# A change to a kernel

A Trainium2 kernel in Tile. Each change is traced through the code before it is run; then its result is given, and at the end why.

## The inputs

From the reference program:

~~~python
D_MODEL = 2048
BATCH = 1
SEQ = 256
DEPTH = 1
DEC_BATCH = 8
DEC_SEQ = 1
PAST_LEN = 2048
PAGE_SIZE = 128
A_CHUNK = 128
A_GROUP_DIM = 128
A_GROUPS = D_MODEL // A_GROUP_DIM
D_A = A_GROUPS * A_GROUP_DIM
B_HEADS = 16
B_HEAD_DIM = 128
D_B = B_HEADS * B_HEAD_DIM
CONV_W = 4
DELTA_CHUNK = 64
D_FF = 4 * D_MODEL
D_IN = 2 * D_A + 4 * D_B + 2 * B_HEADS + 2 * D_MODEL
ALPHA = (2.0 * DEPTH) ** 0.25
BETA_INIT = (8.0 * DEPTH) ** -0.25
LN_EPS = 1e-5
RMS_EPS = 1e-6
kernel_name = "hybrid_gmlp_gated_deltanet_deepnorm_step"
_first_inputs = setup_inputs
_narrow_inputs = setup_inputs
~~~

The reference program's inputs, by name, type and shape:

~~~text
x_prompt: float32 [1, 256, 2048]
x_sample: float32 [8, 1, 2048]
state_conv: float32 [1, 8, 3, 6144]
state_ssm: float32 [1, 8, 16, 128, 128]
w_in: float32 [1, 2048, 16416]
w_s: float32 [1, 16, 128, 128]
b_s: float32 [1, 16, 128]
ln_v_g: float32 [1, 2048]
ln_v_b: float32 [1, 2048]
w_conv: float32 [1, 4, 6144]
a_log: float32 [1, 16]
dt_bias: float32 [1, 16]
w_onorm: float32 [1, 128]
w_proj_a: float32 [1, 2048, 2048]
w_proj_b: float32 [1, 2048, 2048]
w_o: float32 [1, 2048, 2048]
ln1_g: float32 [1, 2048]
ln1_b: float32 [1, 2048]
w_up: float32 [1, 2048, 8192]
w_down: float32 [1, 8192, 2048]
ln2_g: float32 [1, 2048]
ln2_b: float32 [1, 2048]
~~~

## The kernel

This version passes the check below. Parts that the changes do not touch are left out, as marked.

~~~python
from contextlib import ExitStack
import concourse.bass as bass
import concourse.tile as tile
from concourse import mybir
from concourse._compat import with_exitstack
F32 = mybir.dt.float32
F32R = mybir.dt.float32r
AF = mybir.ActivationFunctionType
ALU = mybir.AluOpType
PSUM = bass.MemoryType.PSUM
DRAM = bass.MemoryType.DRAM
P = 128
DM = 2048
KT = 16
TP = 256
TS = 8
T = TP + TS
H = 16
HG = 4
NG = 4
ALPHA = 2.0 ** 0.25
LN_EPS = 1e-5
RMS_EPS = 1e-6
FF_Q = 4
ORDER = "g0 g1 va g2 ga g3 gb u z pa pb wo"
FS_STEP = 1300.0
NUP = 15
NPE = 5
NPOOL = 3
ONV = (5, 10, 14, 15)
START = (("w", 0, 4), ("x", 0, 4), ("w", 4, 8), ("x", 4, 8), ("x", 8, 12), ("b", 1), ("x", 12, 16), ("b", 2), ("b", 3))
LANES = "fdnms"
QB = 5
DB = 6
PSM = 2
PSA = 5
SB = 4
SK = 4
SMB = 4
CVB = 2
RAW = 4
LEAD = 4
BIGB = 6
EB = 8
A_TABLE = 1300.0
V_AHEAD = 3600.0
A_AHEAD = 3000.0
SLACK = 300.0
DMA_LAG = 1700.0
C_CONV = 0
C_LVG = 192
C_LVB = 208
C_L1G = 224
C_L1B = 240
C_L2G = 256
C_L2B = 272
C_ON = 288
NCOL = 289
def stream_plan():
    plan = [("ba", 0)]
    def group(g):
        return [(s, 4 * g + j) for s in ("q", "k", "v") for j in range(HG)]
    for part in ORDER.split():
        kind, _, cut = part.partition(":")
        if kind[0] == "g" and kind[1].isdigit():
            plan += group(int(kind[1]))
        else:
            lo, hi = (int(c) for c in cut.split("-")) if cut else (0, 16)
            plan += [(kind, m) for m in range(lo, hi)]
    for qq in range(FF_Q):
        plan += [("up" if 16 * qq + m >= NUP else "up0", 16 * qq + m) for m in range(16)]
        plan += [("dn%d" % qq, m) for m in range(16)]
    return plan
@with_exitstack
def hybrid_step(ctx: ExitStack, tc: tile.TileContext, I, O):
    nc = tc.nc
    V, S, G_, PE = nc.vector, nc.scalar, nc.gpsimd, nc.tensor
    plan = stream_plan()
    NB = len(plan)
    NH = 2 * NB
    const = ctx.enter_context(tc.tile_pool(name="const", bufs=1))
    bigp = ctx.enter_context(tc.tile_pool(name="big", bufs=BIGB))
    rawp = ctx.enter_context(tc.tile_pool(name="raw", bufs=RAW))
    whp = ctx.enter_context(tc.tile_pool(name="whp", bufs=LEAD + 1))
    wlp = ctx.enter_context(tc.tile_pool(name="wlp", bufs=LEAD))
    ep = ctx.enter_context(tc.tile_pool(name="e", bufs=EB))
    smp = ctx.enter_context(tc.tile_pool(name="sm", bufs=SMB))
    cvp = ctx.enter_context(tc.tile_pool(name="cv", bufs=CVB))
    psm = ctx.enter_context(tc.tile_pool(name="psm", bufs=PSM, space=PSUM))
    psa = ctx.enter_context(tc.tile_pool(name="psa", bufs=PSA, space=PSUM))
    pss = ctx.enter_context(tc.tile_pool(name="pss", bufs=1, space=PSUM))
    pools = {}
    early = ctx.enter_context(ExitStack())
    pools["d"] = early.enter_context(tc.tile_pool(name="dq", bufs=DB))
    pools["q"] = early.enter_context(tc.tile_pool(name="q", bufs=QB))
    pools["s"] = early.enter_context(tc.tile_pool(name="sp", bufs=2))
    dram = ctx.enter_context(tc.tile_pool(name="dram", bufs=1, space=DRAM))
    uid = [0]
    def nm(s):
        uid[0] += 1
        return "%s_%d" % (s, uid[0])
    def big(name, shape=(P, KT, T), dt=F32):
        return bigp.tile(list(shape), dt, tag="big", name=nm(name))
    def qt(name, shape, dt=F32):
        return pools["q"].tile(list(shape), dt, tag="q", name=nm(name))
    def dt_(name, shape):
        return pools["d"].tile(list(shape), F32, tag="d", name=nm(name))
    def spt(name, shape, dt=F32):
        return pools["s"].tile(list(shape), dt, tag=name, name=nm(name))
    def sm(name, shape, dt=F32):
        return smp.tile(list(shape), dt, tag="sm", name=nm(name))
    def et(name, shape=(P, T), dt=F32):
        return ep.tile(list(shape), dt, tag="e", name=nm(name))
    banks = [0]
    def axf(n=1):
        banks[0] -= n
    def ax(shape):
        banks[0] += 1
        return psa.tile(list(shape), F32, tag="ax", name=nm("ax"))
    def st_tile():
        return pss.tile([P, T], F32, tag="st", name=nm("st"))
    clk = {"p": 0.0, "v": 0.0, "a": 0.0, "y": 0.0, "g": 0.0, "d": 0.0}
    rdy = {}
    cur = [{"t": 0.0}]
    def free(ap):
        n = 1
        for x in ap.shape[1:]:
            n *= x
        return n
    def est(e, cost, out, ins, after=0.0):
        t = max(clk[e], after)
        for x in ins:
            if not isinstance(x, float):
                t = max(t, rdy.get(x.tensor.name, 0.0))
        clk[e] = t + cost
        f = clk[e] + 60.0
        rdy[out.tensor.name] = f
        cur[0]["t"] = max(cur[0]["t"], f)
    def dma(q, out, in_, track=True, after=0.0, ready=None, key=None):
        t = max(clk[q], after, rdy.get(in_.tensor.name, 0.0) if ready is None else ready)
        clk[q] = t + (1050.0 if q == "g" else 60.0)
        n = max(out.shape[0] * free(out), in_.shape[0] * free(in_))
        clk["d"] = max(clk["d"], t + 1300.0) + 4.0 * n / 360.0
        f = clk["d"] + (700.0 if out.tensor.name.startswith("raw") else DMA_LAG)
        rdy[key or out.tensor.name] = f
        if track and not out.tensor.name.startswith("out_"):
            cur[0]["t"] = max(cur[0]["t"], f)
        (G_ if q == "g" else nc.sync).dma_start(out=out, in_=in_)
    table = [None]
    TABLED = (AF.Silu, AF.Gelu, AF.Exp, AF.Sqrt, AF.Sigmoid)
    def act_cost(out, func, plain):
        c = 95 + 0.85 * free(out) + (0 if plain else 140)
        if func in TABLED and func != table[0]:
            table[0] = func
            c += A_TABLE
        return c
    def act(out, in_, func, scale=1.0, bias=None, after=0.0):
        plain = isinstance(scale, float) and bias is None
        est("a", act_cost(out, func, plain), out, [in_], after)
        if bias is None:
            S.activation(out=out, in_=in_, func=func, scale=scale)
        else:
            S.activation(out=out, in_=in_, func=func, scale=scale, bias=bias)
    def act_sum(out, in_, func, total):
        est("a", act_cost(out, func, True) + 60.0, out, [in_])
        rdy[total.tensor.name] = rdy[out.tensor.name]
        S.activation(out=out, in_=in_, func=func, accum_out=total)
    def scp(out, in_):
        est("a", act_cost(out, AF.Copy, True), out, [in_])
        S.copy(out=out, in_=in_)
    def vcp(out, in_):
        est("v", 70 + 0.52 * free(out), out, [in_])
        V.tensor_copy(out=out, in_=in_)
    def tt(out, a, b, op, after=0.0):
        est("v", 70 + 1.04 * free(out), out, [a, b], after)
        V.tensor_tensor(out=out, in0=a, in1=b, op=op)
    def ts(out, a, s1, s2, op0, op1=None):
        est("v", 70 + 1.04 * free(out), out, [a])
        if op1 is None:
            V.tensor_scalar(out=out, in0=a, scalar1=s1, scalar2=None, op0=op0)
        else:
            V.tensor_scalar(out=out, in0=a, scalar1=s1, scalar2=s2, op0=op0, op1=op1)
    def stt(out, a, s, b, op0, op1):
        est("v", 130 + 1.04 * free(out), out, [a, b])
        V.scalar_tensor_tensor(out=out, in0=a, scalar=s, in1=b, op0=op0, op1=op1)
    def recip(out, in_):
        est("v", 6.5 * free(out), out, [in_])
        V.reciprocal(out=out, in_=in_)
    def mm(out, lhsT, rhs, start, stop):
        n = free(rhs)
        est("p", max(n * (1.67 if rhs.dtype == F32 else 0.42), 214 if rhs.dtype == F32 else 107), out, [lhsT, rhs])
        PE.matmul(out=out, lhsT=lhsT, rhs=rhs, start=start, stop=stop)
    def tr(out, in_, idt):
        est("p", 109, out, [in_])
        PE.transpose(out, in_, idt)
    def bc_mid(ap, n):
        p, t = ap.shape
        return ap.unsqueeze(1).to_broadcast([p, n, t])
    def rsqrt(out, a, shape, scale=1.0):
        for _ in rsqrt_steps(out, a, shape, scale):
            pass
# ... lines 202 to 215 left out
    cst = const.tile([P, P], F32, name="cst")
    ident = cst
    cols = const.tile([P, NCOL], F32, name="cols")
    ones = const.tile([P, P], F32, name="ones")
    selz = const.tile([P, 255], F32R, name="selz")
    sc8 = const.tile([8, 1], F32, name="sc8")
    rows2 = const.tile([48, 2], F32, name="rows2")
    COL = const.tile([P, 2, 48], F32, name="COL")
    EGC = const.tile([P, 2, H], F32, name="EGC")
    NEG = const.tile([P, 2, H], F32, name="NEG")
    NP = const.tile([P, 6, P], F32, name="NP")
    TI = const.tile([P, 4, P], F32, name="TI")
    KDC = const.tile([P, 2, H], F32, name="KDC")
    EGL = const.tile([P, 2, H], F32, name="EGL")
    QKV = const.tile([P, 3, H, TS], F32, name="QKV")
    QKP = const.tile([P, 3, P], F32, name="QKP")
    ACC = const.tile([P, 2, P], F32, name="ACC")
    ebt = const.tile([P, 6], F32, name="ebt")
    VS = QKV[:, 2]
    MSV = const.tile([P, KT, TS], F32, name="MSV")
    w00 = const.tile([P, H], F32, name="w00")
    bs0 = const.tile([P, H], F32, name="bs0")
    wcv = cols[:, 0:192].rearrange("p (s h t) -> p s h t", s=3, h=16)
    def col(base, m):
        return cols[:, base + m:base + m + 1]
    d_gc = dram.tile([H, T], F32, name="d_gc")
    d_eg = dram.tile([H, T], F32, name="d_eg")
    d_bt = dram.tile([H, T], F32, name="d_bt")
    d_r = dram.tile([NG, 8, T], F32, name="d_r")
    d_n = dram.tile([NG, 2, 4, HG, 32, 32], F32, name="d_n")
    d_t = dram.tile([NG, 2, 4, HG, 8, 4, 32], F32, name="d_t")
    d_p = dram.tile([NG, 2, P, HG, P], F32, name="d_p")
    d_es = dram.tile([2, H * TS], F32, name="d_es")
    d_o = dram.tile([H, P, TP], F32, name="d_o")
    d_ya = dram.tile([KT, P, T], F32, name="d_ya")
    d_sga = dram.tile([KT, P, T], F32, name="d_sga")
    d_sg = dram.tile([KT, P, T], F32, name="d_sg")
    d_z = dram.tile([KT, P, T], F32, name="d_z")
    d_mac = dram.tile([KT, P, T], F32, name="d_mac")
    raw, whi, wlo = {}, {}, {}
    def dma_w(j):
        if j >= NH:
            return
        b, h = divmod(j, 2)
        raw[j] = rawp.tile([P, 8, P], F32, tag="raw", name="raw%d" % j)
        dma("y", out=raw[j], in_=I["wt"][b, :, 8 * h:8 * h + 8, :], after=lo_end.get(j - RAW, 0.0))
    def hi_w(j):
        if j >= NH:
            return
        whi[j] = whp.tile([P, 8, P], F32R, tag="hi", name="hi%d" % j)
        act(whi[j], raw[j], AF.Copy, after=pe_end.get(j - LEAD - 1, 0.0))
    def lo_w(j):
        if j >= NH:
            return
        wlo[j] = wlp.tile([P, 8, P], F32R, tag="lo", name="lo%d" % j)
        tt(wlo[j], raw.pop(j), whi[j].bitcast(F32), ALU.subtract, after=pe_end.get(j - LEAD, 0.0))
        lo_end[j] = clk["v"]
    rhs = {}
    ps_of = {}
    pe_end, lo_end = {}, {}
    def mms(j):
        b, h = divmod(j, 2)
        kind = plan[b][0]
        xh, xl = rhs[kind]
        if h == 0:
            ps_of[b] = psm.tile([P, T + 2], F32, tag="mm", name="mm%d" % b)
        ps = ps_of[b][:, 0:xh.shape[2]]
        hi, lo = whi.pop(j), wlo.pop(j)
        est("p", 24 * 113.0, ps, [hi, lo])
        pe_end[j] = clk["p"]
        for kk in range(8):
            k = 8 * h + kk
            PE.matmul(out=ps, lhsT=hi[:, kk, :], rhs=xh[:, k, :], start=(k == 0), stop=False)
            PE.matmul(out=ps, lhsT=hi[:, kk, :], rhs=xl[:, k, :], start=False, stop=False)
            PE.matmul(out=ps, lhsT=lo[:, kk, :], rhs=xh[:, k, :], start=False, stop=(k == 15))
    lanes = {k: [] for k in LANES}
    done = set()
    slot = [0]
    evacs = []
    main = cur[0]
    def advance(lane):
        while lane:
            name, gen, st = lane[0]
            cur[0] = st
            try:
                st["need"] = next(gen)
                cur[0] = main
                return st["need"]
            except StopIteration:
                cur[0] = main
                lane.pop(0)
                done.add(name)
    def free_now():
        return clk["v"] <= clk["p"] + V_AHEAD and clk["a"] <= clk["p"] + A_AHEAD
    def has_banks(lane, keep):
        need = lane[0][2]["need"]
        return not isinstance(need, int) or banks[0] + need <= PSA - keep
    def step(keep):
        for lane in lanes.values():
            n = 0
            while lane and n < 8 and free_now() and lane[0][2]["t"] <= clk["p"] - SLACK and has_banks(lane, keep):
                n += 1
                if advance(lane) == "wait":
                    break
    def require(name):
        while name not in done:
            own = [ln for ln in lanes.values() if any(c[0] == name for c in ln)]
            if own and has_banks(own[0], 0) and advance(own[0]) != "wait":
                continue
            if not any(lanes.values()):
                raise RuntimeError("no chain " + name)
            for lane in lanes.values():
                if lane and lane not in own and has_banks(lane, 0):
                    advance(lane)
    def run_evacs():
        for gen in list(evacs):
            if next(gen, done) is done:
                evacs.remove(gen)
    def queue(lane, name, gen):
        lanes[lane].append((name, gen, {"t": 0.0, "need": 0}))
    def wait_for(*names):
        while not all(n in done for n in names):
            yield "wait"
    ten = {}
    def split2(hi, lo, src):
        act(hi, src, AF.Copy)
        tt(lo, src, hi.bitcast(F32), ALU.subtract)
    def ba_chain(ps):
        RW = qt("RW", (48, T))
        V.memset(RW[0:32, :], 0.0)
        act(RW[0:16, :], ps[0:16, :], AF.Sigmoid)
        sl = slice(32, 48)
        nx = qt("nx", (48, T))
        dt = rows2[sl, 1:2]
        rl = qt("rl", (48, T))
        act(rl[sl, :], ps[sl, :], AF.Relu, bias=dt)
        act(nx[sl, :], ps[sl, :], AF.Abs, bias=dt)
        dma("g", out=d_bt, in_=RW[0:16, :])
        yield
        z = qt("z", (48, T))
        ea = rows2[sl, 0:1]
        act(z[sl, :], nx[sl, :], AF.Exp, scale=-1.0)
        act(ea, ea, AF.Exp)
        t = qt("t", (48, T))
# ... lines 360 to 377 left out
        yield
        V.tensor_tensor_scan(out=RW[sl, :], data0=t[sl, :], data1=rl[sl, :], initial=0.0, op0=ALU.mult, op1=ALU.add)
        act(z[sl, :], RW[sl, :], AF.Exp)
        dma("g", out=d_gc, in_=RW[sl, :])
        dma("g", out=d_eg, in_=z[sl, :])
        yield 1
        pc = ax([P, 2, 48])
        for c in range(2):
            tr(pc[:, c, :], RW[0:48, c * P:(c + 1) * P], ident[0:48, 0:48])
        for i, src in enumerate((z[sl, TP:T], RW[0:16, TP:T])):
            dma("g", out=d_es[i].rearrange("(h b) -> h b", b=TS), in_=src)
        yield
        for i in range(2):
# ... lines 391 to 441 left out
        def flush():
            for ps, c, i in pend:
                act(ten["vtok"][i][:, c], ps, AF.Copy)
                axf()
            pend.clear()
# ... lines 447 to 470 left out
    def flat(G, b0, shape):
        v = G[:, b0:b0 + 4, :].rearrange("p a t -> p (a t)")[:, 0:1024]
        return v.rearrange("p (c h d) -> p c h d", c=2, h=HG)
    def vsam(G):
        v = G[:, 8:12, :].rearrange("p a t -> p (a t)")[:, 1024:1056]
        return v.rearrange("p (h b) -> p h b", h=HG)
    def norm_chain(g):
        G = ten["G%d" % g]
        h0 = HG * g
        hs = slice(h0, h0 + HG)
        X = G[:, 12:16, :]
# ... lines 482 to 488 left out
        def wv(t):
            return wcv[:, :, hs, t].unsqueeze(3).to_broadcast([P, 3, HG, TS])
# ... lines 491 to 502 left out
        for i in range(6):
# ... lines 504 to 522 left out
            yield
        a = et("a", (8, T))
        ts(a, st[0:8, :], RMS_EPS, None, ALU.add)
        r = et("r", (8, T))
        yield from rsqrt_steps(r, a, (8, T), scale=sc8)
        dma("g", out=d_r[g], in_=r)
        yield
# ... lines 530 to 535 left out
        dma("y", out=X, in_=d_r[g, 0:4, :].partition_broadcast(P))
        scp(out=QKV[:, 1, hs, :], in_=G[:, 4:8, TP:T])
        yield
        yield
        tt(G[:, 0:4, :], G[:, 0:4, :], X, ALU.mult)
        yield
        scp(out=QKV[:, 0, hs, :], in_=G[:, 0:4, TP:T])
        scp(out=QKV[:, 2, hs, :], in_=vsam(G))
        yield
    def delta_chain(g):
        yield from wait_for("ba", "n%d" % g)
        G = ten["G%d" % g]
        h0 = HG * g
        hs = slice(h0, h0 + HG)
        R, kd = flat(G, 8, 4), flat(G, 12, 4)
        qd = G[:, 4:8, 0:P]
        nd, tdd = d_n[g], d_t[g]
        yield 2
        D = [dt_("D", (P, HG, P)) for _ in range(2)]
        for c in range(2):
            dma("y", out=D[c], in_=d_gc[hs, c * P:(c + 1) * P].partition_broadcast(P))
        bN = sm("bN", (P, 32))
        for kq in range(4):
            dma("y", out=bN[32 * kq:32 * kq + 32, :],
                in_=d_bt[hs, 0:TP].rearrange("h (x i) -> x h i", i=32))
        pv = [ax([P, 4, P]) for _ in range(2)]
        for c in range(2):
            for a in range(4):
                tr(pv[c][:, a, :], R[:, c, a, :], ident)
        yield
        for c in range(2):
# ... lines 567 to 570 left out
            yield
        for c in range(2):
            act(D[c], D[c], AF.Exp)
            G_.affine_select(out=D[c], in_=D[c], pattern=[[0, HG], [1, P]], base=0, channel_multiplier=-1,
                             compare_op=ALU.is_ge, fill=0.0)
        Pm = []
        def diag_out(c):
            for a in range(4):
                s_ = slice(32 * a, 32 * a + 32)
                dma("y", out=nd[c, a].rearrange("h j i -> j h i"), in_=Pm[c][s_, :, s_])
        for c in range(2):
            yield 2
            pp, pa = ax([P, HG, P]), ax([P, HG, P])
            for h in range(HG):
                kc = G[:, 4 + h, c * P:(c + 1) * P]
                mm(out=pp[:, h, :], lhsT=kc, rhs=kc, start=True, stop=True)
                mm(out=pa[:, h, :], lhsT=kc, rhs=G[:, h, c * P:(c + 1) * P], start=True, stop=True)
            yield
            pm = dt_("P", (P, HG, P))
            tt(pm, pp, D[c], ALU.mult)
            tt(D[c], pa, D[c], ALU.mult)
            axf(2)
            Pm.append(pm)
        yield 2
        pk = [ax([P, HG, P]) for _ in range(2)]
        for c in range(2):
            for h in range(HG):
                tr(pk[c][:, h, :], G[:, 4 + h, c * P:(c + 1) * P], ident)
        for c in range(2):
            diag_out(c)
            dma("y", out=d_p[g, c], in_=Pm[c])
        Pm = None
        yield
        for h in range(HG):
            act(kd[:, 0, h, :], pk[0][:, h, :], AF.Copy, scale=KDC[:, 0, h0 + h:h0 + h + 1])
        axf()
        yield
        for h in range(HG):
            act(kd[:, 1, h, :], pk[1][:, h, :], AF.Copy, scale=KDC[:, 1, h0 + h:h0 + h + 1])
        axf()
        dma("y", out=qd, in_=d_eg[hs, P:2 * P].partition_broadcast(P))
        yield
        N = [dt_("N", (P, 16, 32)) for _ in range(2)]
        ndf = nd.rearrange("c a h j i -> (c a h) j i")
        for s in range(2):
            for kq in range(4):
                dma("y", out=N[s][32 * kq:32 * kq + 32], in_=ndf[:, 16 * s:16 * s + 16, :])
        yield
        tt(qd, G[:, 0:4, P:2 * P], qd, ALU.mult)
        yield
        Tt = G[:, 0, 0:256].rearrange("p (k i) -> p k i", i=32)
        dma("y", out=Tt, in_=I["eye"])
        yield
        yield
        tt(Tt, Tt, bc_mid(bN, 8), ALU.mult)
        for s in range(2):
            tt(N[s], N[s], bc_mid(bN, 16), ALU.mult)
        yield
        cost = 0.0
        tmp = None
        for j in range(31):
            n, m = 31 - j, j // 4 + 1
            if tmp is None:
                tmp = et("tmp", (P, 256))
            tv = tmp[:, 0:n * m].rearrange("p (m n) -> p m n", n=n)
            src = N[j // 16][:, j % 16, j + 1:32]
            tt(tv, bc_mid(src, m), Tt[:, 0:m, j].unsqueeze(2).to_broadcast([P, m, n]), ALU.mult)
            tt(Tt[:, 0:m, j + 1:32], Tt[:, 0:m, j + 1:32], tv, ALU.subtract)
            cost += 2 * (130 + 1.05 * n * m)
            if cost > FS_STEP and j < 30:
                cost, tmp = 0.0, None
                yield
        yield
        for kq in range(4):
            dma("y", out=tdd.rearrange("c a h k q i -> (c a h) k q i")[:, :, kq, :], in_=Tt[32 * kq:32 * kq + 32])
        N = tmp = bN = None
        yield
        yield
        if g:
            yield from wait_for("f%d" % (g - 1))
        load_blocks(g, 0)
        yield
        yield
        queue("f", "f%d" % g, final_chain(g, D))
    def pair(b, a):
        return (0, 3, 5)[b] + a - b - 1
    def load_blocks(g, c):
        for h in range(HG):
            sh = slice(32 * h, 32 * h + 32)
            dma("y", out=TI[sh, :, sh], in_=d_t[g][c, :, h].rearrange("a k q i -> (k q) a i"))
        for b in range(3):
            for h in range(HG):
                sh = slice(32 * h, 32 * h + 32)
                o = pair(b, b + 1)
                dma("y", out=NP[sh, o:o + 3 - b, sh],
                    in_=d_p[g, c, 32 * b:32 * b + 32, h, 32 * b + 32:P].rearrange("j (a i) -> j a i", i=32))
    def solve(Rc, vn):
        for a in range(4):
            if a:
                yield 1
                ps = ax([P, P])
                for b in range(a):
                    mm(out=ps, lhsT=NP[:, pair(b, a), :], rhs=Rc[:, b, :], start=(b == 0), stop=(b == a - 1))
                yield
                tt(Rc[:, a, :], Rc[:, a, :], ps, ALU.subtract)
                axf()
            yield 1
            pt = ax([P, P])
            mm(out=pt, lhsT=TI[:, a, :], rhs=Rc[:, a, :], start=True, stop=True)
            yield
            act(Rc[:, a, :], pt, AF.Copy)
            axf()
            yield
            at = rdy[Rc.tensor.name]
            for h in range(HG):
                dma("y", out=vn[32 * a:32 * a + 32, h], in_=Rc[32 * h:32 * h + 32, a, :], ready=at, key="vn",
                    track=(a == 3))
    def final_chain(g, Am):
        G = ten.pop("G%d" % g)
        h0 = HG * g
        hs = slice(h0, h0 + HG)
        R, kd = flat(G, 8, 4), flat(G, 12, 4)
        sv = flat(G, 0, 4)
        s1, vn = sv[:, 0], sv[:, 1]
        qd = G[:, 4:8, 0:P]
        ks = G[:, 4:8, P:2 * P]
        yield from solve(R[:, 0], vn)
        load_blocks(g, 1)
        yield
        yield 2
        ps1, po = ax([P, HG, P]), ax([P, HG, P])
        for h in range(HG):
            mm(out=ps1[:, h, :], lhsT=kd[:, 0, h, :], rhs=vn[:, h, :], start=True, stop=True)
        for h in range(HG):
            mm(out=po[:, h, :], lhsT=Am[0][:, h, :], rhs=vn[:, h, :], start=True, stop=True)
        yield
        act(s1, ps1, AF.Copy)
# ... lines 708 to 711 left out
        for h in range(HG):
            mm(out=pks[:, h, :], lhsT=G[:, 4 + h, P:2 * P], rhs=s1[:, h, :], start=True, stop=True)
        yield
        for h in range(HG):
            act(ks[:, h, :], pks[:, h, :], AF.Copy, scale=NEG[:, 1, h0 + h:h0 + h + 1])
        axf()
        yield
        at = rdy[G.tensor.name]
        for a in range(4):
            for h in range(HG):
                dma("y", out=vn[32 * h:32 * h + 32, a], in_=ks[32 * a:32 * a + 32, h], ready=at)
        yield
        yield
        tt(R[:, 1], R[:, 1], vn, ALU.add)
        yield from solve(R[:, 1], vn)
        yield
        yield 2
        po, ps2 = ax([P, HG, P]), ax([P, HG, P])
        for h in range(HG):
            mm(out=po[:, h, :], lhsT=qd[:, h, :], rhs=s1[:, h, :], start=True, stop=False)
            mm(out=po[:, h, :], lhsT=Am[1][:, h, :], rhs=vn[:, h, :], start=False, stop=True)
        for h in range(HG):
            mm(out=ps2[:, h, :], lhsT=kd[:, 1, h, :], rhs=vn[:, h, :], start=True, stop=True)
        yield
        act(R[:, 1], po, AF.Copy)
        for h in range(HG):
            stt(s1[:, h, :], s1[:, h, :], EGL[:, 1, h0 + h:h0 + h + 1], ps2[:, h, :], ALU.mult, ALU.add)
        axf(2)
        dma("g", out=O["ssm_p"][hs].rearrange("h k v -> k h v"), in_=s1)
        yield
        ss = et("ss", (P, 2, HG))
        for c in range(2):
            for h in range(HG):
                act_sum(kd[:, c, h, :], R[:, c, h, :], AF.Square, ss[:, c, h:h + 1])
            yield
        a = et("oa", (P, 2, HG))
        ts(a, ss, 1.0 / P, RMS_EPS, ALU.mult, ALU.add)
        r = et("or", (P, 2, HG))
        yield from rsqrt_steps(r, a, (P, 2, HG))
        yield
        for c in range(2):
            tt(R[:, c], R[:, c], r[:, c].unsqueeze(2).to_broadcast([P, HG, P]), ALU.mult)
        yield 2
        pt = [ax([P, HG, P]) for _ in range(2)]
# ... lines 756 to 764 left out
    def load_state(i, pool, bufs):
        t = pool.tile([P, SK, P], F32, tag="s", bufs=bufs, name=nm("Ss"))
        dma("y", out=t, in_=I["ssm"][:, SK * i:SK * i + SK, :], track=False)
        return t
    def sample_chain():
        yield from wait_for("ba", "n0", "n1", "n2", "n3")
        st = {i: load_state(i, pools["s"], SB) for i in range(SB)}
        NT = P // SK
# ... lines 773 to 795 left out
        e, be, ne, kq, ss, rr = (ebt[:, i:i + 1] for i in range(6))
# ... lines 797 to 819 left out
    def ya_chain():
        yield from wait_for("f2")
        hi, lo = big("yah", dt=F32R), big("yal", dt=F32R)
        t = {}
# ... lines 824 to 834 left out
    def yb_chain():
        yield from wait_for("f3", "samp", "ya")
        hi, lo = big("ybh", dt=F32R), big("ybl", dt=F32R)
        t = {}
# ... lines 839 to 858 left out
        for _ in range(3):
# ... lines 860 to 872 left out
    def ft(name, shape):
        return pools["f"].tile(list(shape), F32, tag="l", bufs=7, name=nm(name))
    ln = {}
    def ln_begin(r):
        st = st_tile()
        mm(out=st, lhsT=ones, rhs=r[:, 0, :], start=True, stop=True)
        c = ft("lc", (P, T))
        act(c, st, AF.Copy, scale=1.0 / P)
        ln["c"] = c
        ln["s1"] = ft("ls1", (P, T))
        ln["s2"] = ft("ls2", (P, T))
    def ln_sub(r, m):
        tt(r[:, m, :], r[:, m, :], ln["c"], ALU.subtract)
    def ln_sq(r, m):
        if m == 0:
            act(ln["s2"], r[:, 0, :], AF.Square)
            return None
        sq = et("lsq", (P, T))
        act(sq, r[:, m, :], AF.Square)
        return sq
    def ln_acc(r, m, sq):
        if m == 0:
            vcp(out=ln["s1"], in_=r[:, 0, :])
        else:
            tt(ln["s1"], ln["s1"], r[:, m, :], ALU.add)
            tt(ln["s2"], ln["s2"], sq, ALU.add)
# ... lines 899 to 913 left out
        rsqrt(rs, a, (P, T), scale=sign)
        ln.clear()
        return md, rs
    def evac_ba(b, m, ps):
        pb = qt("pb", (48, T))
        act(pb, ps[0:48, :], AF.Copy)
        queue("n", "ba", ba_chain(pb))
        yield
# ... lines 922 to 934 left out
    def evac_qkv(b, kind, m, ps):
# ... lines 936 to 938 left out
        if jj == 0:
# ... lines 940 to 944 left out
            ten["tail%d" % g] = cvp.tile([P, 3, HG, 11], F32, tag="tail", name="tail%d" % g)
        G = ten["G%d" % g]
        tail = ten["tail%d" % g]
        cv = et("cv", (P, 3 + T))
        G_.memset(cv[:, 0:3], 0.0)
        cb = 4 * (16 * s + m)
        act(cv[:, 3:3 + T], ps, AF.Copy)
        ac = et("ac", (P, TP))
        act(ac, ps[:, 0:TP], AF.Copy, scale=col(cb, 3))
        yield
        for t in (2, 1, 0):
            stt(ac, cv[:, t:t + TP], col(cb, t), ac, ALU.mult, ALU.add)
        G_.tensor_copy(out=tail[:, s, j, :], in_=cv[:, 3 + TP - 3:3 + T])
        yield
        if s == 2:
            vp = G[:, 8:12, :].rearrange("p a t -> p (a t)")[:, 0:1024].rearrange("p (x h i) -> p x h i", h=HG, i=32)
            act(vp[:, :, j, :], ac.rearrange("p (x i) -> p x i", i=32), AF.Silu)
        else:
            act(G[:, jj, 0:TP], ac, AF.Silu)
        if jj == 11:
            queue("n", "n%d" % g, norm_chain(g))
            queue("d", "d%d" % g, delta_chain(g))
    def evac_u(b, m, ps):
        gu = et("gu")
        act(gu, ps, AF.Gelu)
        pm = ax([P, 2, P])
        for c in range(2):
            mm(out=pm[:, c, :], lhsT=ten["vtok"][m // 4][:, c, m % 4, :], rhs=ten["ws"][m // 2][0][:, m % 2, :], start=True, stop=True)
        bsv = ten["ws"].pop(m // 2)[1][:, 1, :] if m % 2 else ten["ws"][m // 2][1][:, 0, :]
        yield
        mx = et("mx", (P, 2, P))
        tt(mx, pm, bc_mid(bsv, 2), ALU.add)
        axf()
        tt(gu[:, 0:TP], mx.rearrange("p c t -> p (c t)"), gu[:, 0:TP], ALU.mult)
        tt(gu[:, TP:T], MSV[:, m, :], gu[:, TP:T], ALU.mult)
        dma("g", out=d_ya[m], in_=gu)
        if m == 15:
            ten.pop("vtok")
            queue("s", "ya", ya_chain())
    def load_ws(i):
        w = et("ws", (P, 2, P))
        dma("y", out=w, in_=I["wst"][:, 2 * i:2 * i + 2, :])
        G_.affine_select(out=w, in_=w, pattern=[[0, 2], [1, P]], base=0, channel_multiplier=-1,
                         compare_op=ALU.is_ge, fill=0.0)
        bs = et("bs", (P, 2, P))
        dma("y", out=bs, in_=I["b_s"][2 * i:2 * i + 2, :].partition_broadcast(P))
        ten.setdefault("ws", {})[i] = (w, bs)
    def evac_gate(b, kind, m, ps):
        sg = et("sg")
        act(sg, ps, AF.Sigmoid)
        dma("g", out=(d_sga if kind == "ga" else d_sg)[m], in_=sg)
        yield
    def evac_pa(b, m, ps):
        t = ten["mc"].pop(m)[0]
        tt(t, ps, t, ALU.mult)
        dma("g", out=d_mac[m], in_=t)
        yield
    def evac_z(b, m, ps):
        sz = et("sz")
        act(sz, ps, AF.Silu)
        dma("g", out=d_z[m], in_=sz)
        if m == 15:
            queue("s", "yb", yb_chain())
        yield
    def load_mc(kind, m):
        t = [et("mc")]
        if kind == "pa":
            dma("y", out=t[0], in_=d_sga[m])
        else:
            dma("y", out=t[0], in_=d_mac[m])
            t.append(et("sgb"))
            dma("y", out=t[1], in_=d_sg[m])
        ten.setdefault("mc", {})[m] = t
    def evac_pb(b, m, ps):
        if m == 0:
            rhs["wo"] = (big("mh", dt=F32R), big("ml", dt=F32R))
        t, sg = ten["mc"].pop(m)
        tt(sg, ps, sg, ALU.mult)
        tt(t, t, sg, ALU.add)
        hi, lo = rhs["wo"]
        act(hi[:, m, :], t, AF.Copy)
        yield
        tt(lo[:, m, :], t, hi[:, m, :].bitcast(F32), ALU.subtract)
    def evac_wo(b, m, ps):
        if m == 0:
            early.close()
            pools["f"] = ctx.enter_context(tc.tile_pool(name="ff", bufs=1))
# ... lines 1032 to 1075 left out
    def x1_chain():
# ... lines 1077 to 1079 left out
        x1l = pools["f"].tile([P, KT, T], F32R, tag="x1l", name="x1l")
# ... lines 1081 to 1144 left out
    def ln_tail(r):
# ... lines 1146 to 1150 left out
        p2 = psm.tile([P, T + 2], F32, tag="mm", name="mmln")[:, 0:T]
# ... lines 1152 to 1165 left out
        def sub(eng):
            lo, hi = subs.pop(0) if eng is V else subs.pop()
            eng.tensor_tensor(out=r[:, lo:hi, :], in0=r[:, lo:hi, :], in1=bc_mid(md, hi - lo), op=ALU.add)
        for _ in range(NPOOL):
# ... lines 1170 to 1194 left out
    def evac(b):
        kind, m = plan[b]
        ps = ps_of.pop(b)
        if kind != "up0":
            ps = ps[:, 0:T]
        if kind == "ba":
            return evac_ba(b, m, ps)
        elif kind == "va":
            return evac_va(b, m, ps)
        elif kind in "qkv":
            return evac_qkv(b, kind, m, ps)
        elif kind == "u":
            return evac_u(b, m, ps)
        elif kind in ("ga", "gb"):
            return evac_gate(b, kind, m, ps)
        elif kind == "pa":
            return evac_pa(b, m, ps)
        elif kind == "pb":
            return evac_pb(b, m, ps)
        elif kind == "z":
            return evac_z(b, m, ps)
        elif kind == "wo":
            return evac_wo(b, m, ps)
        elif kind in ("up", "up0"):
            return evac_up(b, m, ps)
        else:
            return evac_dn(b, int(kind[2:]), m, ps)
    with tc.manual_schedule():
# ... lines 1223 to 1226 left out
        raw[0] = rawp.tile([P, 8, P], F32, tag="raw", name="raw0")
        for part in START:
            if part[0] == "w":
                sl = slice(*part[1:])
                dma("y", out=raw[0][:, sl, :], in_=I["wt"][0, :, sl, :])
            elif part[0] == "x":
                sl = slice(*part[1:])
                dma("y", out=xs[:, sl, :], in_=I["xt"][:, sl, :])
            else:
                dma_w(part[1])
        dma("y", out=cst, in_=I["cst"])
        dma("y", out=rows2, in_=I["rows2"])
        dma("y", out=cols, in_=I["cols"])
        dma("g", out=w00, in_=I["w00"].partition_broadcast(P))
        dma("g", out=bs0, in_=I["bs0"].partition_broadcast(P))
        G_.memset(ones, 1.0)
        G_.memset(selz.bitcast(F32), 0.0)
        G_.memset(selz.bitcast(F32)[:, 127:128], 1.0)
        G_.memset(NP, 0.0)
        G_.memset(TI, 0.0)
        G_.memset(sc8, 1.0)
        G_.memset(sc8[0:4, :], float(P) ** -0.5)
        whi[0] = whp.tile([P, 8, P], F32R, tag="hi", name="hi0")
        wlo[0] = wlp.tile([P, 8, P], F32R, tag="lo", name="lo0")
        for part in START:
            if part[0] == "w":
                sl = slice(*part[1:])
                split2(whi[0][:, sl, :], wlo[0][:, sl, :], raw[0][:, sl, :])
                if part[2] == 8:
                    raw.pop(0)
                    dma_w(RAW)
            elif part[0] == "x":
                for k in range(part[1], part[2], 2):
                    split2(xh[:, k:k + 2, :], xl[:, k:k + 2, :], xs[:, k:k + 2, :])
            elif part[1] < LEAD:
                hi_w(part[1])
                if part[1] < LEAD - 1:
                    lo_w(part[1])
                    dma_w(part[1] + RAW)
        xs = None
        for j in range(NH):
            slot[0] = j
            b, h = divmod(j, 2)
            kind, m = plan[b]
            if j == 40:
                dma("g", out=O["conv_keep"], in_=I["conv_keep"])
            if h == 0 and b + 2 < NB and plan[b + 2] == ("u", 0):
                load_ws(0)
            if h == 0:
# ... lines 1276 to 1281 left out
                    if m == 0:
                        require("ya" if kind == "pa" else "yb")
                    load_mc(kind, m)
                elif kind == "up" and m == NUP:
                    require("x1")
            mms(j)
            step(1 if any(k == "u" for k, _ in plan[b:b + 4]) else 0)
            hi_w(j + LEAD)
            lo_w(j + LEAD - 1)
            dma_w(j + LEAD - 1 + RAW)
            run_evacs()
            if h == 1:
                gen = evac(b)
                if next(gen, done) is not done:
                    evacs.append(gen)
        while evacs:
            run_evacs()
_OUT_SHAPES = {
    "y": (P, KT, T),
    "tails": (P, 3, H, 11),
    "ssm_p": (H, P, P),
    "v_s": (P, KT, TS),
# ... lines 1304 to 1306 left out
def arrange(inputs):
    import numpy as np
    f = {k: np.asarray(v) for k, v in inputs.items()}
    f32 = np.float32
    w_in = f["w_in"][0]
    plan = stream_plan()
    wt = np.zeros((len(plan), P, KT, P), f32)
    def put(b, w):
        wt[b] = w.reshape(KT, P, -1).transpose(1, 0, 2)
    cut = {"u": 0, "va": 2048, "q": 4096, "k": 6144, "v": 8192, "z": 10240, "ga": 12320, "gb": 14368}
    for b, (kind, m) in enumerate(plan):
        if kind == "ba":
            wt[b, :, :, 0:16] = w_in[:, 12288:12304].reshape(KT, P, 16).transpose(1, 0, 2)
            wt[b, :, :, 32:48] = w_in[:, 12304:12320].reshape(KT, P, 16).transpose(1, 0, 2)
        elif kind in cut:
            c = cut[kind] + P * m
# ... lines 1323 to 1326 left out
        else:
            qq = int(kind[2:])
            put(b, f["w_down"][0][DM * qq:DM * (qq + 1), P * m:P * m + P])
    x = np.concatenate([f["x_prompt"][0], f["x_sample"][:, 0]], axis=0)
    xt = np.ascontiguousarray(x.T.reshape(KT, P, T).transpose(1, 0, 2))
    def cvec(v):
        return v[0].reshape(-1, P).T
    cols = np.concatenate(
        [f["w_conv"][0].reshape(4, 48, P).transpose(2, 1, 0).reshape(P, 192)]
        + [cvec(f[n]) for n in ("ln_v_g", "ln_v_b", "ln1_g", "ln1_b", "ln2_g", "ln2_b", "w_onorm")], axis=1)
    rows2 = np.zeros((48, 2), f32)
    rows2[32:48, 0] = f["a_log"][0]
    rows2[32:48, 1] = f["dt_bias"][0]
    cst = np.eye(P, dtype=f32)
    eye = np.eye(32, dtype=f32).reshape(8, 4, 32).transpose(1, 0, 2)
    eye = np.ascontiguousarray(np.broadcast_to(eye[:, None], (4, 32, 8, 32))).reshape(P, 8, 32)
    sc = f["state_conv"][0]
    return {
        "wt": wt,
        "xt": xt,
        "cols": np.ascontiguousarray(cols),
        "rows2": rows2,
        "cst": cst,
        "eye": eye,
        "sconv": np.ascontiguousarray(sc.reshape(TS, 3, 3, H, P).transpose(4, 2, 3, 1, 0)),
        "conv_keep": np.ascontiguousarray(sc[:, 1:]),
        "ssm": np.ascontiguousarray(f["state_ssm"][0].transpose(1, 0, 2, 3)).reshape(P, P, P),
        "wst": np.ascontiguousarray(f["w_s"][0].transpose(2, 0, 1)),
        "b_s": np.ascontiguousarray(f["b_s"][0]),
        "w00": np.ascontiguousarray(f["w_s"][0][:, 0, 0]),
        "bs0": np.ascontiguousarray(f["b_s"][0][:, 0]),
    }
def assemble(r):
    import numpy as np
    y = r["y"].transpose(2, 1, 0).reshape(T, DM)
    tails = r["tails"].transpose(3, 1, 2, 0).reshape(11, 3 * DM)
    conv_s = np.concatenate([r["conv_keep"], tails[3:, None]], axis=1)
    v_s = r["v_s"].transpose(2, 1, 0).reshape(TS, DM)
    return (
        np.ascontiguousarray(y[:TP])[None],
        np.ascontiguousarray(y[TP:])[:, None],
        np.ascontiguousarray(tails[:3])[None, None],
        r["ssm_p"][None, None],
        np.ascontiguousarray(v_s)[None, :, None],
        conv_s[None],
        np.ascontiguousarray(r["ssm_s"].reshape(H, TS, P, P).transpose(1, 0, 2, 3))[None],
    )
def kernel(**inputs):
    import concourse.bacc as _bacc
    from concourse.bass_utils import run_bass_kernel_spmd as _run
    arrays = arrange(inputs)
    nc = _bacc.Bacc("TRN2", target_bir_lowering=False, num_devices=1)
    ins = {n: nc.dram_tensor("in_" + n, a.shape, mybir.dt.from_np(a.dtype), kind="ExternalInput").ap()
           for n, a in arrays.items()}
    outs = {n: nc.dram_tensor("out_" + n, s, F32, kind="ExternalOutput").ap() for n, s in _OUT_SHAPES.items()}
    with tile.TileContext(nc) as tc:
        hybrid_step(tc, ins, outs)
    r = _run(nc, [{"in_" + n: a for n, a in arrays.items()}], core_ids=[0])
    return assemble({n: r.results[0]["out_" + n] for n in _OUT_SHAPES})
~~~

## The check

Each version is built for the chip and then run in the instruction-level simulator with its race detector on. The run must end, and the outputs must be finite and agree with the reference within bounds. A version can fail by a data race, a semaphore race, a deadlock, NaN or inf, wrong values, a read of memory that it has not written, or a refusal by the build. The simulator fills memory that was never written with NaN and refuses most reads of bytes that still belong to an earlier tile. Tile gives a tile its slot at its first write; tiles of one tag take their slots in the order in which the code first writes them, while other ready work may be reordered; a deadlock over slots is found when the kernel is built. The race detector takes semaphore waits and drains, with what follows from them, as order. Queue order serves between TensorE's matmuls and transposes, except in the row-tile case below; on another engine it does not order a compute instruction's write after an earlier compute instruction's read, whatever the distance. It also counts as data races, when nothing orders them, two engines on one PSUM bank and 32-partition quadrant, reads included; two matmuls from different row tiles of one tiling mode into one bank and quadrant; and two Pool instructions in which different Q7 cores both read or both write the same 16 partitions, the cores being counted from each operand's start partition. A wait on an engine's compute instruction covers its earlier compute instructions. Most reads of SBUF or PSUM bytes last written under another tensor's name are refused, padding included.

## Change 1, to the kernel above

~~~diff
--- before.py
+++ after.py
@@ -31,10 +31,10 @@
 START = (("w", 0, 4), ("x", 0, 4), ("w", 4, 8), ("x", 4, 8), ("x", 8, 12), ("b", 1), ("x", 12, 16), ("b", 2), ("b", 3))
 LANES = "fdnms"
 QB = 5
-DB = 6
+DB = 7
 PSM = 2
 PSA = 5
-SB = 4
+SB = 3
 SK = 4
 SMB = 4
 CVB = 2
@@ -46,7 +46,7 @@
 V_AHEAD = 3600.0
 A_AHEAD = 3000.0
 SLACK = 300.0
-DMA_LAG = 1700.0
+DMA_LAG = 1000.0
 C_CONV = 0
 C_LVG = 192
 C_LVB = 208
@@ -55,7 +55,8 @@
 C_L2G = 256
 C_L2B = 272
 C_ON = 288
-NCOL = 289
+C_HM = 289
+NCOL = 293
 def stream_plan():
     plan = [("ba", 0)]
     def group(g):
@@ -136,13 +137,13 @@
         f = clk[e] + 60.0
         rdy[out.tensor.name] = f
         cur[0]["t"] = max(cur[0]["t"], f)
-    def dma(q, out, in_, track=True, after=0.0, ready=None, key=None):
-        t = max(clk[q], after, rdy.get(in_.tensor.name, 0.0) if ready is None else ready)
+    def dma(q, out, in_, track=True, after=0.0):
+        t = max(clk[q], after, rdy.get(in_.tensor.name, 0.0))
         clk[q] = t + (1050.0 if q == "g" else 60.0)
         n = max(out.shape[0] * free(out), in_.shape[0] * free(in_))
         clk["d"] = max(clk["d"], t + 1300.0) + 4.0 * n / 360.0
         f = clk["d"] + (700.0 if out.tensor.name.startswith("raw") else DMA_LAG)
-        rdy[key or out.tensor.name] = f
+        rdy[out.tensor.name] = f
         if track and not out.tensor.name.startswith("out_"):
             cur[0]["t"] = max(cur[0]["t"], f)
         (G_ if q == "g" else nc.sync).dma_start(out=out, in_=in_)
@@ -240,10 +241,11 @@
         return cols[:, base + m:base + m + 1]
     d_gc = dram.tile([H, T], F32, name="d_gc")
     d_eg = dram.tile([H, T], F32, name="d_eg")
-    d_bt = dram.tile([H, T], F32, name="d_bt")
+    d_bt = dram.tile([2, H, P], F32, name="d_bt")
     d_r = dram.tile([NG, 8, T], F32, name="d_r")
-    d_n = dram.tile([NG, 2, 4, HG, 32, 32], F32, name="d_n")
-    d_t = dram.tile([NG, 2, 4, HG, 8, 4, 32], F32, name="d_t")
+    d_n = dram.tile([NG, 2, HG, 4, 32, 32], F32, name="d_n")
+    d_t = dram.tile([NG, 2, 8, 64, 32], F32, name="d_t")
+    d_y = dram.tile([NG, 3, P, HG, P], F32, name="d_y")
     d_p = dram.tile([NG, 2, P, HG, P], F32, name="d_p")
     d_es = dram.tile([2, H * TS], F32, name="d_es")
     d_o = dram.tile([H, P, TP], F32, name="d_o")
@@ -350,7 +352,7 @@
         rl = qt("rl", (48, T))
         act(rl[sl, :], ps[sl, :], AF.Relu, bias=dt)
         act(nx[sl, :], ps[sl, :], AF.Abs, bias=dt)
-        dma("g", out=d_bt, in_=RW[0:16, :])
+        dma("g", out=d_bt.rearrange("c h t -> h c t"), in_=RW[0:16, 0:TP].rearrange("h (c t) -> h c t", c=2))
         yield
         z = qt("z", (48, T))
         ea = rows2[sl, 0:1]
@@ -555,9 +557,9 @@
         for c in range(2):
             dma("y", out=D[c], in_=d_gc[hs, c * P:(c + 1) * P].partition_broadcast(P))
         bN = sm("bN", (P, 32))
-        for kq in range(4):
-            dma("y", out=bN[32 * kq:32 * kq + 32, :],
-                in_=d_bt[hs, 0:TP].rearrange("h (x i) -> x h i", i=32))
+        for c in range(2):
+            dma("y", out=bN[64 * c:64 * c + 64, :],
+                in_=d_bt[c, hs].rearrange("h (a i) -> (h a) i", i=32).unsqueeze(0).to_broadcast([4, 16, 32]))
         pv = [ax([P, 4, P]) for _ in range(2)]
         for c in range(2):
             for a in range(4):
@@ -574,10 +576,6 @@
             G_.affine_select(out=D[c], in_=D[c], pattern=[[0, HG], [1, P]], base=0, channel_multiplier=-1,
                              compare_op=ALU.is_ge, fill=0.0)
         Pm = []
-        def diag_out(c):
-            for a in range(4):
-                s_ = slice(32 * a, 32 * a + 32)
-                dma("y", out=nd[c, a].rearrange("h j i -> j h i"), in_=Pm[c][s_, :, s_])
         for c in range(2):
             yield 2
             pp, pa = ax([P, HG, P]), ax([P, HG, P])
@@ -596,11 +594,15 @@
         for c in range(2):
             for h in range(HG):
                 tr(pk[c][:, h, :], G[:, 4 + h, c * P:(c + 1) * P], ident)
-        for c in range(2):
-            diag_out(c)
+        dg = et("dg", (P, 2, HG, 32))
+        for c in range(2):
             dma("y", out=d_p[g, c], in_=Pm[c])
-        Pm = None
-        yield
+            for a in range(4):
+                s_ = slice(32 * a, 32 * a + 32)
+                scp(out=dg[s_, c], in_=Pm[c][s_, :, s_])
+        Pm = pm = None
+        yield
+        dma("y", out=nd.rearrange("c h a j i -> (a j) c h i"), in_=dg)
         for h in range(HG):
             act(kd[:, 0, h, :], pk[0][:, h, :], AF.Copy, scale=KDC[:, 0, h0 + h:h0 + h + 1])
         axf()
@@ -611,10 +613,10 @@
         dma("y", out=qd, in_=d_eg[hs, P:2 * P].partition_broadcast(P))
         yield
         N = [dt_("N", (P, 16, 32)) for _ in range(2)]
-        ndf = nd.rearrange("c a h j i -> (c a h) j i")
         for s in range(2):
-            for kq in range(4):
-                dma("y", out=N[s][32 * kq:32 * kq + 32], in_=ndf[:, 16 * s:16 * s + 16, :])
+            for c in range(2):
+                ndf = nd[c].rearrange("h a j i -> (h a) j i")[:, 16 * s:16 * s + 16, :]
+                dma("y", out=N[s][64 * c:64 * c + 64], in_=ndf.unsqueeze(0).to_broadcast([4, 16, 16, 32]))
         yield
         tt(qd, G[:, 0:4, P:2 * P], qd, ALU.mult)
         yield
@@ -641,8 +643,8 @@
                 cost, tmp = 0.0, None
                 yield
         yield
-        for kq in range(4):
-            dma("y", out=tdd.rearrange("c a h k q i -> (c a h) k q i")[:, :, kq, :], in_=Tt[32 * kq:32 * kq + 32])
+        for c in range(2):
+            dma("y", out=tdd[c].rearrange("k p i -> p k i"), in_=Tt[64 * c:64 * c + 64])
         N = tmp = bN = None
         yield
         yield
@@ -655,16 +657,31 @@
     def pair(b, a):
         return (0, 3, 5)[b] + a - b - 1
     def load_blocks(g, c):
-        for h in range(HG):
-            sh = slice(32 * h, 32 * h + 32)
-            dma("y", out=TI[sh, :, sh], in_=d_t[g][c, :, h].rearrange("a k q i -> (k q) a i"))
-        for b in range(3):
-            for h in range(HG):
-                sh = slice(32 * h, 32 * h + 32)
-                o = pair(b, b + 1)
-                dma("y", out=NP[sh, o:o + 3 - b, sh],
-                    in_=d_p[g, c, 32 * b:32 * b + 32, h, 32 * b + 32:P].rearrange("j (a i) -> j a i", i=32))
-    def solve(Rc, vn):
+        W = dt_("W", (P, 4, P))
+        dma("y", out=W[:, 0:3, :], in_=d_p[g, c, 0:96].rearrange("(b j) h i -> (j h) b i", b=3))
+        dma("y", out=W[:, 3, :], in_=d_t[g, c].rearrange("k (q h a) i -> (k q h) (a i)", q=4, h=HG))
+        ten["W"] = W
+    def spread_blocks():
+        W = ten.pop("W")
+        hm = cols[:, C_HM:C_HM + 4]
+        for b in range(4):
+            n = 32 * (3 - b) if b < 3 else P
+            o = NP[:, pair(b, b + 1):pair(b, b + 1) + 3 - b, :] if b < 3 else TI
+            tt(o.rearrange("p a (i h) -> p (a i) h", h=4), W[:, b, P - n:P].unsqueeze(2).to_broadcast([P, n, 4]),
+               bc_mid(hm, n), ALU.mult)
+    def repack(t, src, to_blocks, dst):
+        if to_blocks:
+            dma("y", out=t, in_=src)
+        else:
+            dma("y", out=t.rearrange("(a i) h v -> (i h) a v", a=4), in_=src)
+        yield
+        yield
+        if to_blocks:
+            dma("y", out=dst, in_=t.rearrange("(a i) h v -> (i h) a v", a=4))
+        else:
+            dma("y", out=dst, in_=t)
+        yield
+    def solve(Rc):
         for a in range(4):
             if a:
                 yield 1
@@ -681,10 +698,6 @@
             act(Rc[:, a, :], pt, AF.Copy)
             axf()
             yield
-            at = rdy[Rc.tensor.name]
-            for h in range(HG):
-                dma("y", out=vn[32 * a:32 * a + 32, h], in_=Rc[32 * h:32 * h + 32, a, :], ready=at, key="vn",
-                    track=(a == 3))
     def final_chain(g, Am):
         G = ten.pop("G%d" % g)
         h0 = HG * g
@@ -694,9 +707,12 @@
         s1, vn = sv[:, 0], sv[:, 1]
         qd = G[:, 4:8, 0:P]
         ks = G[:, 4:8, P:2 * P]
-        yield from solve(R[:, 0], vn)
+        spread_blocks()
+        yield
+        yield from solve(R[:, 0])
         load_blocks(g, 1)
-        yield
+        yield from repack(d_y[g, 0], R[:, 0], False, vn)
+        spread_blocks()
         yield 2
         ps1, po = ax([P, HG, P]), ax([P, HG, P])
         for h in range(HG):
@@ -716,14 +732,11 @@
             act(ks[:, h, :], pks[:, h, :], AF.Copy, scale=NEG[:, 1, h0 + h:h0 + h + 1])
         axf()
         yield
-        at = rdy[G.tensor.name]
-        for a in range(4):
-            for h in range(HG):
-                dma("y", out=vn[32 * h:32 * h + 32, a], in_=ks[32 * a:32 * a + 32, h], ready=at)
-        yield
+        yield from repack(d_y[g, 1], ks, True, vn)
         yield
         tt(R[:, 1], R[:, 1], vn, ALU.add)
-        yield from solve(R[:, 1], vn)
+        yield from solve(R[:, 1])
+        yield from repack(d_y[g, 2], R[:, 1], False, vn)
         yield
         yield 2
         po, ps2 = ax([P, HG, P]), ax([P, HG, P])
@@ -957,8 +970,8 @@
         G_.tensor_copy(out=tail[:, s, j, :], in_=cv[:, 3 + TP - 3:3 + T])
         yield
         if s == 2:
-            vp = G[:, 8:12, :].rearrange("p a t -> p (a t)")[:, 0:1024].rearrange("p (x h i) -> p x h i", h=HG, i=32)
-            act(vp[:, :, j, :], ac.rearrange("p (x i) -> p x i", i=32), AF.Silu)
+            vp = G[:, 8:12, :].rearrange("p a t -> p (a t)")[:, 0:1024].rearrange("p (x i h) -> p x i h", h=HG, i=32)
+            act(vp[:, :, :, j], ac.rearrange("p (x i) -> p x i", i=32), AF.Silu)
         else:
             act(G[:, jj, 0:TP], ac, AF.Silu)
         if jj == 11:
@@ -1242,8 +1255,6 @@
         G_.memset(ones, 1.0)
         G_.memset(selz.bitcast(F32), 0.0)
         G_.memset(selz.bitcast(F32)[:, 127:128], 1.0)
-        G_.memset(NP, 0.0)
-        G_.memset(TI, 0.0)
         G_.memset(sc8, 1.0)
         G_.memset(sc8[0:4, :], float(P) ** -0.5)
         whi[0] = whp.tile([P, 8, P], F32R, tag="hi", name="hi0")
@@ -1285,15 +1296,15 @@
                 elif kind == "up" and m == NUP:
                     require("x1")
             mms(j)
-            step(1 if any(k == "u" for k, _ in plan[b:b + 4]) else 0)
             hi_w(j + LEAD)
             lo_w(j + LEAD - 1)
-            dma_w(j + LEAD - 1 + RAW)
             run_evacs()
             if h == 1:
                 gen = evac(b)
                 if next(gen, done) is not done:
                     evacs.append(gen)
+            step(1 if any(k == "u" for k, _ in plan[b:b + 4]) else 0)
+            dma_w(j + LEAD - 1 + RAW)
         while evacs:
             run_evacs()
 _OUT_SHAPES = {
@@ -1334,12 +1345,13 @@
     cols = np.concatenate(
         [f["w_conv"][0].reshape(4, 48, P).transpose(2, 1, 0).reshape(P, 192)]
         + [cvec(f[n]) for n in ("ln_v_g", "ln_v_b", "ln1_g", "ln1_b", "ln2_g", "ln2_b", "w_onorm")], axis=1)
+    cols = np.concatenate([cols, np.tile(np.eye(4, dtype=f32), (32, 1))], axis=1)
     rows2 = np.zeros((48, 2), f32)
     rows2[32:48, 0] = f["a_log"][0]
     rows2[32:48, 1] = f["dt_bias"][0]
     cst = np.eye(P, dtype=f32)
     eye = np.eye(32, dtype=f32).reshape(8, 4, 32).transpose(1, 0, 2)
-    eye = np.ascontiguousarray(np.broadcast_to(eye[:, None], (4, 32, 8, 32))).reshape(P, 8, 32)
+    eye = np.ascontiguousarray(np.broadcast_to(eye[None, :, None], (2, 4, 16, 8, 32))).reshape(P, 8, 32)
     sc = f["state_conv"][0]
     return {
         "wt": wt,
~~~

### Trace

1. Hunks in order.
 - DB 6→7, SB 4→3, DMA_LAG 1700→1000. NCOL 293 adds C_HM.
 - `dma` loses `ready` and `key`.
 - DRAM: d_bt [2,H,P], d_n [NG,2,HG,4,32,32], d_t [NG,2,8,64,32], new d_y.
 - ba_chain: the d_bt write.
 - delta_chain: bN load, diag_out replaced by tile `dg` (tag "e"), N loads, d_t write.
 - load_blocks fills `W` (tag "d"); spread_blocks builds NP and TI on VectorE; repack goes through d_y.
 - solve drops its vn DMAs; final_chain gains spreads and repacks.
 - evac_qkv: v order (x i h). NP/TI memsets removed.
 - Main loop: `step` and `dma_w` move after `evac`.
 - arrange: four mask columns, new eye order.

2. Space. A "d" tile is 4·128·4 = 2048 B; an "s" tile is SK·P·4 = 2048 B. One more and one fewer cancel. cols goes from 1156 to 1172 B. dg is 2·4·32·4 = 1024 B, below an (P, 3+T) "e" tile. Growth is negligible.

3. Row order of R. `vp[:, :, :, j]` puts token 32x+i of head j at column 128x+4i+j. `R[:, c, a, :]` is transposed, so its rows become 4i+h. Are all columns written? j runs 0..3, x 0..7, i 0..31: 1024 columns, while vsam starts at 1024. The lines between pv and R (567 to 570) are left out; nothing printed there depends on the row order.

4. bN. d_bt[c, hs] as (h a) i has strides 128 and 32, which merge. Broadcast by 4, partition 64c+16q+4h+a gets beta[c,h,32a..]. The write `c h t -> h c t` fills both chunks from RW[0:16, 0:256]. The 3-D source against a 2-D SBUF slice has a counterpart in the old bN load, [8,4,32] against [32,32]. The Trainium skill warns about an SBUF pattern stepping partitions in a later dim; here the destination is written as a plain 64-partition slice, and the lead dim stays the partition.

5. N. dg[32a+j, c, h, i] = Pm[c][32a+j, h, 32a+i]; c in 0..1 and a in 0..3 cover all 128 partitions. ScalarE starts are 0, 32, 64, 96, input and output alike. The DRAM view (a j) merges (1024 = 32·32), and c stride 16384 = 4·4096 merges with h, so the write needs three dims. The N load takes (h a) with stride 1024 and rows 16s..16s+15, again repeated four times: partition 64c+16q+4h+a. This matches bN.

6. Eye. `eye[None, :, None]` broadcast to (2,4,16,8,32) gives partition 64c+16q+x the rows 4k+q. The substitution is per partition, so j=0, j=15 (N[0]) and j=30 (N[1][:,14]) work with unchanged indices. Order of c, q, h, a agrees with steps 4 and 5.

7. d_t. Tt[64c:64c+64] goes to [k, p, i] with p = 16q+4h+a. The reader's strides are k 2048, q 512, h 128, a 32: (k q h) merges to 128 rows of stride 128. Row 4r+h with r = 4k+q holds T of head h, columns (a i). Complete and written before the read under the same DRAM tile.

8. W for P. d_p[g,c,0:96] viewed (j h) b i: row 4j+h, plane b holds Pm[32b+j, h, :]. In spread_blocks b=0 gives n=96 into NP 0:3 from columns 32..127; b=1 gives n=64 into 3:5; b=2 gives n=32 into 5:6; b=3 gives n=128 into TI. All six NP planes and all four TI planes are fully overwritten, so removing the memsets leaves no unwritten bytes. The mask is eye(4) tiled, hm[p,h'] = 1 where p mod 4 = h'. Could 0·NaN arise? D passes affine_select with fill 0 before Pm is formed, so the masked exponentials do not enter. Column total is 192+96+1+4 = 293.

9. VectorE operands: W, cols, output NP/TI, all SBUF at partition 0, three-dimensional. Legal.

10. repack. With to_blocks false, t[32a+i, h] receives R row 4i+h, plane a; vn then loads by token. With it true, ks by token is stored, and vn row 4i+h, plane a is loaded, which is what `tt(R[:, 1], R[:, 1], vn, ...)` needs. The third call restores token order before po and ps2. Three slabs of d_y, each written wholly before its read. The Trainium skill says that one queue does not order two DMAs, only the completion semaphore; d_y is a tile of the dram pool, so its dependency is tracked and gets that wait.

11. ten["W"] holds one entry. delta g loads chunk 0 only after `wait_for("f%d" % (g - 1))`; final g pops it before load_blocks(g, 1), and spreads that one before ending. No clobbering. NP and TI are overwritten after solve's matmuls in code order, a tracked write-after-read.

12. Slots of "d". Worst overlap: D of g (2), W (1), D of g+1 (2), P or N (2) = 7 = DB. P's last accesses (d_p DMAs, scp) precede N's first write, and `pm` is cleared too. A third group cannot join, since delta g+1 stops at the wait for f of g. Exactly enough.

13. Slots of "e". dg stays live over one yield before its DMA, and its name is kept until the generator ends. Can eight other tiles be live? evac_qkv holds two, delta's tmp one, final's ss, oa, or three; norm_chain and rsqrt_steps are partly hidden. The overlap depends on the modelled clock. No cycle can be formed from printed lines, yet this is open.

14. Main loop. mms pops whi[j] before hi_w(j+4), as earlier. lo_w(j+3) pops raw before dma_w(j+7): live raws are j+4..j+7, four. For evac_u, step at most fills banks to 4 while a u is near, and its ax is the fifth; run_evacs frees it in the next slot, before that slot's step. With `ba`, the chain may start in its own slot; pb is already written.

15. SB=3. load_state passes bufs=SB and the first loads are range(SB). The remaining rotation is partly left out; nothing printed fixes four. No printed call still passes `ready` or `key`.

16. Weighing: layouts agree end to end, every new byte is written before it is read, and the "d" count meets its limit exactly. The riskiest new access is NP and TI without memset, closed by step 8's full cover. What remains is a possible slot deadlock in "e", tied to hidden lines and the changed clock. The forecast is a pass.

Verdict before the run: it passes the check (chance of passing: 79 in 100).

### Result

The version passed the check.

## Why change 1 passed

A near version deadlocked:

~~~text
DeadlockException: Deadlock detected!
Tile W_152_3614 (needed by I-3615, InstDMACopy from kernel.py::149) is waiting for a slot of tag 'd' of pool 'dq' (bufs=6); all of that tag's slots are held by D_121_3155, D_122_3156, D_76_2015, D_77_2016, N_147_3568, N_148_3569.
If the tiles on a line above must be live at the same time, raise bufs= for their tag or give some of them another tag.
  line 1395, in kernel: with tile.TileContext(nc) as tc:
~~~

From that version to this one:

~~~diff
--- before.py
+++ after.py
@@ -32,8 +32,8 @@
 LANES = "fdnms"
 QB = 5
-DB = 6
+DB = 7
 PSM = 2
 PSA = 5
-SB = 4
+SB = 3
 SK = 4
 SMB = 4
@@ -242,5 +242,5 @@
     d_gc = dram.tile([H, T], F32, name="d_gc")
     d_eg = dram.tile([H, T], F32, name="d_eg")
-    d_bt = dram.tile([H, T], F32, name="d_bt")
+    d_bt = dram.tile([2, H, P], F32, name="d_bt")
     d_r = dram.tile([NG, 8, T], F32, name="d_r")
     d_n = dram.tile([NG, 2, HG, 4, 32, 32], F32, name="d_n")
@@ -353,5 +353,5 @@
         act(rl[sl, :], ps[sl, :], AF.Relu, bias=dt)
         act(nx[sl, :], ps[sl, :], AF.Abs, bias=dt)
-        dma("g", out=d_bt, in_=RW[0:16, :])
+        dma("g", out=d_bt.rearrange("c h t -> h c t"), in_=RW[0:16, 0:TP].rearrange("h (c t) -> h c t", c=2))
         yield
         z = qt("z", (48, T))
@@ -560,6 +560,5 @@
         for c in range(2):
             dma("y", out=bN[64 * c:64 * c + 64, :],
-                in_=d_bt[hs, c * P:(c + 1) * P].rearrange("h (a i) -> h a i", i=32).unsqueeze(0)
-                .to_broadcast([4, HG, 4, 32]))
+                in_=d_bt[c, hs].rearrange("h (a i) -> (h a) i", i=32).unsqueeze(0).to_broadcast([4, 16, 32]))
         pv = [ax([P, 4, P]) for _ in range(2)]
         for c in range(2):
@@ -602,5 +601,5 @@
                 s_ = slice(32 * a, 32 * a + 32)
                 scp(out=dg[s_, c], in_=Pm[c][s_, :, s_])
-        Pm = None
+        Pm = pm = None
         yield
         dma("y", out=nd.rearrange("c h a j i -> (a j) c h i"), in_=dg)
~~~

The tight place is tag "d". While `final_chain` of one group runs, its two `D` tiles stay live as `Am`. The next group's `delta_chain` holds two more `D` and its two `N`, whose last readers are in the `for j in range(31)` loop. `load_blocks(g, 1)` then takes `W`. That is 2 + 2 + 2 + 1 = 7, and `DB = 7` covers it.

The near version has the same chains with `DB = 6`. Its message shows exactly this set: `D_76_2015`, `D_77_2016`, `D_121_3155`, `D_122_3156`, `N_147_3568` and `N_148_3569` hold all six slots, and `W_152_3614` waits. The caller is likely `load_blocks(g, 1)`: the one in `delta_chain` comes after `N = tmp = bN = None` and after the wait for the previous group's final chain. No `P` tile is among the holders, so nothing in the message ties `Pm = pm = None` to this deadlock. The deciding rule, simultaneous live tiles against `bufs`, comes from the message. The extra 2048-byte slot is paid for by `SB = 3`.

The new data path holds too. `spread_blocks` writes `NP` 0:3, 3:5, 5:6 and all of `TI`, which replaces the removed memsets.

On a chip. No chip run of this version is shown, and a pass in the simulator leaves that open.

The trace in hindsight. Step 12 decided it: its count of 2, 1, 2 and 2 recounts to 7, and the six holders plus the waiting `W` confirm the `N` case. Step 8's cover of `NP` and `TI` also recounts. The pass settles the doubt left open in step 13 on tag "e", and those left in steps 4, 14 and 15 on the `bN` view, on `evac_va` and on `SB`, for this build and simulator only. Steps 3, 13, 14 and 15 rested partly on left-out lines. `DB = 7` with `pm` left uncleared is not run.

To carry over. When a change adds a tile to a tag shared by interleaved chains, count the tiles of all chains live at its first write, including those passed on as arguments, and compare the total with `bufs`. Where memsets are dropped, check that the new writes cover every plane.
